# A change to a kernel

A Trainium2 kernel in Tile. Each change is traced through the code before it is run; then its result is given, and at the end why.

## The inputs

From the reference program:

~~~python
D_MODEL = 1024
BATCH = 1
SEQ = 256
DEPTH = 2
HEAD_DIM = 64
N_HEADS_A = 8
N_KV_A = 2
HPG_A = N_HEADS_A // N_KV_A
N_HEADS_B = 8
N_HEADS = N_HEADS_A + N_HEADS_B
WIDTH_A = N_HEADS_A * HEAD_DIM
WIDTH_B = N_HEADS_B * HEAD_DIM
MIX_WIDTH = WIDTH_A + WIDTH_B
KV_A = N_KV_A * HEAD_DIM
IN_SPLITS = (WIDTH_A, KV_A, KV_A, KV_A, KV_A, KV_A, KV_A, N_HEADS_A * 3, WIDTH_B, WIDTH_B, WIDTH_B)
IN_WIDTH = sum(IN_SPLITS)
CMP_LEN = 32
CMP_STRIDE = 16
CMP_HIDDEN = 256
SEL_BLOCK = 64
SEL_TOPK = 16
WIN_A = 512
NSA_QBLOCK = 64
DIL_PAIRS = ((128, 1), (512, 4), (2048, 16))
N_BUCKETS = 32
MAX_DISTANCE = 2048
D_FF = 2816
N_EXPERTS = 8
TOP_K = 2
D_FF_EXPERT = 3584
MOE_CHUNK = 256
RMS_EPS = 1e-6
NEG = -1e30
SCALE = HEAD_DIM ** -0.5
kernel_name = 'hymba_nsa_dilated_moe_trunk'
_drawn_inputs = setup_inputs
def setup_inputs(seed: int = 0) -> dict:
    key = jax.random.key(seed)
    k = jax.random.split(key, 24)
    n_dense = (DEPTH + 1) // 2
    n_moe = DEPTH // 2
    def nrm(kk, shape, scale):
        return jax.random.normal(kk, shape, jnp.float32) * scale
    def gain(kk, shape):
        return 1.0 + 0.02 * jax.random.normal(kk, shape, jnp.float32)
    return {
        'x': nrm(k[0], (BATCH, SEQ, D_MODEL), 1.0),
        'rel_bias': nrm(k[1], (N_BUCKETS, N_HEADS), 0.5),
        'attn_norm': gain(k[2], (DEPTH, D_MODEL)),
        'w_in': nrm(k[3], (DEPTH, D_MODEL, IN_WIDTH), D_MODEL ** -0.5),
        'nsa_q_norm': gain(k[4], (DEPTH, HEAD_DIM)),
        'nsa_k_norm': gain(k[5], (DEPTH, 3, HEAD_DIM)),
        'cmp_pos': nrm(k[6], (DEPTH, 2, CMP_LEN, HEAD_DIM), 0.1),
        'cmp_w1': nrm(k[7], (DEPTH, 2, CMP_LEN * HEAD_DIM, CMP_HIDDEN), (CMP_LEN * HEAD_DIM) ** -0.5),
        'cmp_b1': nrm(k[8], (DEPTH, 2, CMP_HIDDEN), 0.01),
        'cmp_w2': nrm(k[9], (DEPTH, 2, CMP_HIDDEN, HEAD_DIM), CMP_HIDDEN ** -0.5),
        'dil_q_norm': gain(k[10], (DEPTH, HEAD_DIM)),
        'dil_k_norm': gain(k[11], (DEPTH, HEAD_DIM)),
        'out_norm': gain(k[12], (DEPTH, MIX_WIDTH)),
        'w_out': nrm(k[13], (DEPTH, MIX_WIDTH, D_MODEL), MIX_WIDTH ** -0.5),
        'ffn_norm': gain(k[14], (DEPTH, D_MODEL)),
        'ffn_w_gate': nrm(k[15], (n_dense, D_MODEL, D_FF), D_MODEL ** -0.5),
        'ffn_w_up': nrm(k[16], (n_dense, D_MODEL, D_FF), D_MODEL ** -0.5),
        'ffn_w_down': nrm(k[17], (n_dense, D_FF, D_MODEL), D_FF ** -0.5),
        'router_w': nrm(k[18], (n_moe, D_MODEL, N_EXPERTS), D_MODEL ** -0.5),
        'exp_w_gate': nrm(k[19], (n_moe, N_EXPERTS, D_MODEL, D_FF_EXPERT), D_MODEL ** -0.5),
        'exp_w_up': nrm(k[20], (n_moe, N_EXPERTS, D_MODEL, D_FF_EXPERT), D_MODEL ** -0.5),
        'exp_w_down': nrm(k[21], (n_moe, N_EXPERTS, D_FF_EXPERT, D_MODEL), D_FF_EXPERT ** -0.5),
    }
def setup_inputs(seed=0):
    import zlib
    import numpy as np
    out = dict(_drawn_inputs(seed))
    spreads = {}
    factors = {'nsa_k_norm': 3.559, 'cmp_b1': 3.361, 'dil_q_norm': 2.712, 'dil_k_norm': 3.335}
    for name, (base, spread) in spreads.items():
        noise = np.random.default_rng([zlib.crc32(name.encode()), seed]).standard_normal(out[name].shape)
        drawn = base * np.exp(spread * noise) if base else spread * noise
        out[name] = jnp.asarray(drawn.astype(out[name].dtype))
    for name, factor in factors.items():
        out[name] = (out[name] * factor).astype(out[name].dtype)
    return out
~~~

## The kernel

This version passes the check below. Parts that the changes do not touch are left out, as marked.

~~~python
import math
from contextlib import ExitStack
import numpy as np
import concourse.bass as bass
import concourse.tile as tile
from concourse import mybir
from concourse._compat import with_exitstack
F32 = mybir.dt.float32
F32R = mybir.dt.float32r
I32 = mybir.dt.int32
U32 = mybir.dt.uint32
AF = mybir.ActivationFunctionType
# ... lines 13 to 16 left out
S = 256
NT = 2
D = 1024
KD = 8
L = 2
HD = 64
DFF = 2816
KFF = DFF // 128
NE = 8
FE = 3584
EPS = 1e-6
BIG = 1e30
# ... lines 29 to 49 stand in the diff
    def take_raw(self, i):
        self.load(i + 1)
        _, nk, w = self.specs[i]
        return self.raw.pop(i)[:, :nk * w].rearrange("p (k w) -> p k w", w=w)
    def take(self):
        while self.used in self.plain:
            self.used += 1
        raw = self.take_raw(self.used).rearrange("p k w -> p (k w)")
        _, nk, w = self.specs[self.used]
        self.used += 1
# ... lines 60 to 67 stand in the diff
    nc = tc.nc
    pe, act, dve, pool, sp = nc.tensor, nc.scalar, nc.vector, nc.gpsimd, nc.sync
    const = ctx.enter_context(tc.tile_pool(name="const", bufs=1))
    main = ctx.enter_context(tc.tile_pool(name="main", bufs=1))
    ps = ctx.enter_context(tc.tile_pool(name="ps", bufs=2, space=PSUM))
    dram = ctx.enter_context(tc.tile_pool(name="dram", bufs=1, space=DRAM))
    def bank(tag, bufs, name):
        return ps.tile([128, 512], F32, name=name, tag=tag, bufs=bufs)
    def mm_bank(name):
        return bank("mm", MM, name)
    def tr_bank(name):
        return bank("tr", TR, name)
    def cmp_bank(name):
        return bank("cmp", 1, name)
    def acc_bank(name):
        return bank("acc", ACC, name)
    specs, plain, w1_at = [], set(), []
# ... lines 85 to 92 left out
    for l in range(L):
        w = T["w_in"][l]
        for c0, cw in A_CHUNKS:
            cols(w, 0, 4, c0, cw)
            cols(w, 4, 4, c0, cw)
        for i, (c0, cw) in enumerate(B_CHUNKS):
# ... lines 99 to 107 left out
        for k0 in (0, 4):
            for c0 in (0, 512):
                cols(w, k0, 4, c0, 512)
        if l % 2 == 0:
            for c0, cw in FFN_CHUNKS:
                for w in (T["ffn_w_gate"][l // 2], T["ffn_w_up"][l // 2]):
                    cols(w, 0, 4, c0, cw)
                    cols(w, 4, 4, c0, cw)
            for c0 in (0, 512):
                for k0 in range(0, KFF, 4):
# ... lines 118 to 123 stand in the diff
                    for w in (T["exp_w_gate"][l // 2, e], T["exp_w_up"][l // 2, e]):
                        cols(w, 0, 4, c * 512, 512)
                        cols(w, 4, 4, c * 512, 512)
                if i > 0:
# ... lines 128 to 134 stand in the diff
    for t in range(NT):
        sp.dma_start(out=h[t], in_=T["x"][0, t * 128:(t + 1) * 128, :])
# ... lines 137 to 146 stand in the diff
    act.dma_start(out=vec1[R_ON:R_POS], in_=T["out_norm"].rearrange("l (k p) -> (l k) p", p=128))
    act.dma_start(out=vec1[R_POS:R_B1], in_=T["cmp_pos"].rearrange("l v (q r) d -> (l v q) (r d)", r=2))
    act.dma_start(out=vec1[R_B1:R_END], in_=T["cmp_b1"].rearrange("l v (u p) -> (l v u) p", p=128))
    tv1 = tr_bank("tv1")
# ... lines 151 to 156 left out
    def late_constants():
# ... lines 158 to 167 left out
        wr = const.tile([128, KD, NE], F32, name="wr")
        pool.dma_start(out=wr, in_=T["router_w"][0].rearrange("(k p) e -> p k e", p=128))
        tv2 = tr_bank("tv2")
        pe.transpose(tv2[:, :12], vec2.rearrange("p r d -> p (r d)"), ident[:12, :12])
        hg = const.tile([128, 12], F32, name="hg")
        act.activation(hg, tv2[:, :12], AF.Copy)
        qg = const.tile([128, 12], F32, name="qg")
# ... lines 175 to 182 stand in the diff
        cn = apool.tile([16, 512], F32, name="cn", tag="ns", bufs=2)
        pool.dma_start(out=cn, in_=T["c_neg"])
        b = tr_bank("bias")
        pe.matmul(b[0:16, :], relb, oh, start=True, stop=True)
        rv = apool.tile([16, 512], F32, name="rv", tag="pt", bufs=2)
        dve.scalar_tensor_tensor(out=rv, in0=b[0:16, :], scalar=-1.0, in1=cn, op0=ALU.mult, op1=ALU.add)
        sp.dma_start(out=scr, in_=rv)
# ... lines 190 to 196 left out
        for _ in range(3):
# ... lines 198 to 205 left out
    def row_rstd(src, n, name):
        ss = main.tile([128, NT], F32, name="ss", tag="ss_" + name, bufs=2)
        for t in range(NT):
            junk = main.tile([128, D], mybir.dt.bfloat16, name="junk", tag="junk")
            act.activation(junk[:, :n], src[t], AF.Square, accum_out=ss[:, t:t + 1])
        return rsqrt(mean_eps(ss, [128, NT], n, name), [128, NT], name)
    def split_psum(hi, lo, src, scale=None):
        if scale is None:
            act.activation(hi, src, AF.Copy)
            dve.tensor_tensor(out=lo, in0=src, in1=hi.bitcast(F32), op=ALU.subtract)
        else:
            act.activation(hi, src, AF.Copy, scale=scale)
            dve.scalar_tensor_tensor(out=lo, in0=src, scalar=scale, in1=hi.bitcast(F32),
                                     op0=ALU.mult, op1=ALU.subtract)
    def transpose_split(src, row, l, hi, lo, ks):
        for i in range(0, len(ks), 2):
            b = tr_bank("ut").rearrange("p (k t) -> p k t", k=2)
            for j in range(2):
                c = (i + j) * 128
                for t in range(NT):
# ... lines 226 to 238 stand in the diff
                dve.scalar_tensor_tensor(out=f, in0=y[t], scalar=scale[:, t:t + 1], in1=f, op0=ALU.mult, op1=ALU.add)
    def parts():
# ... lines 241 to 246 stand in the diff
        pe.matmul(dst, xh, wl, start=False, stop=last)
    def dense(dst, hi, lo, cw):
        for half in range(2):
            wh, wl = ws.take()
            for kk in range(4):
                k = half * 4 + kk
                for t in range(NT):
# ... lines 254 to 264 stand in the diff
            return tbl[:, hd, last:(last - n * step if last >= n * step else None):-step]
        rs = row_rstd(h, D, "h")
        pa = apool.tile([128, NT, W_A], F32, name="pa", tag="pa")
        pb = apool.tile([128, NT, 1536], F32, name="pb")
        def project(c0, cw, off=0):
# ... lines 270 to 275 left out
        def head_rstd(src, n, name, scale=None):
# ... lines 277 to 289 left out
        def norm_heads(dst, pj, c0, name, paired=False):
# ... lines 291 to 319 left out
        def branch(units, t, qt, kt, vcol, vpj, tbl, o, den):
            J = 128 * (t + 1)
            x0 = 128 * (1 - t)
            nj = t + 1
            def front(u):
                b = tr_bank("sc")
                ns = apool.tile([128, 512], F32, name="ns", tag="ns", bufs=2)
                mn = apool.tile([128, 4], F32, name="mn", tag="mn", bufs=3)
                for i, (hd, p0, qi, ki, _) in enumerate(u):
                    pe.matmul(b[:, i * J:(i + 1) * J], qt[p0:p0 + 64, qi, t * 128:(t + 1) * 128],
# ... lines 330 to 336 stand in the diff
                return u, ns
            def back(ns, k):
                b = tr_bank("pT")
                for i in range(4):
                    pe.transpose(b[:, i * 128:(i + 1) * 128], ns[:, i * 128:(i + 1) * 128], ident)
                pt = apool.tile([128, 512], F32, name="pt", tag="pt", bufs=2)
                if k % 2:
                    act.activation(pt, b, AF.Copy)
                else:
                    dve.tensor_copy(pt, b)
                return pt
            def last(u, pt):
                for i, (hd, p0, qi, ki, vc) in enumerate(u):
                    for j in range(nj):
                        c = (i * nj + j) * 128
                        pe.matmul(o[:, hd * HD:(hd + 1) * HD], pt[:, c:c + 128],
                                  vpj[:, j, vcol + vc:vcol + vc + HD], start=(j == 0), stop=(j == nj - 1))
            for k, u in enumerate(units):
                _, ns = front(u)
                last(u, back(ns, k))
# ... lines 357 to 416 left out
            th = apool.tile([128, 4, 32], F32, name="th")
# ... lines 418 to 446 left out
        def compressed(t, qt, kct, bd):
            b = [tr_bank("cs").rearrange("p (i n) -> p i n", n=128) for _ in range(2)]
            for hd in range(8):
                g, i = divmod(hd, 4)
                pe.matmul(b[g][:, i, 0:16], qt[g * 64:g * 64 + 64, i, t * 128:(t + 1) * 128],
                          kct[g * 64:g * 64 + 64, g, :], start=True, stop=True)
            cs = apool.tile([128, 8, NCMP], F32, name="cs", tag="cs")
# ... lines 454 to 460 stand in the diff
            dve.tensor_tensor(out=cs, in0=cs, in1=mn.unsqueeze(2).to_broadcast([128, 8, NCMP]), op=ALU.subtract)
            act.activation(cp[t][:, :, 0:NCMP], cs, AF.Exp, scale=-1.0)
            den = apool.tile([128, 8], F32, name="cden", tag="cden")
            dve.tensor_reduce(out=den, in_=cp[t][:, :, 0:NCMP], axis=AX.X, op=ALU.add)
            b = tr_bank("cpT")
            pe.transpose(b[:, 0:128], cp[t].rearrange("p i n -> p (i n)"), ident)
            ct = apool.tile([128, 128], F32, name="ct", tag="ct")
            act.activation(ct, b[:, 0:128], AF.Copy)
            o = acc_bank("oc")
# ... lines 470 to 477 stand in the diff
            heads_t(kt[:, 0:1], pa, 768, 1, hg[:, 3 + l * 3:4 + l * 3])
            heads_t(kt[:, 1:2], pa, 1024, 1, hg[:, 4 + l * 3:5 + l * 3])
# ... lines 480 to 484 left out
            for br, vcol in ((1, 896), (2, 1152)):
# ... lines 486 to 488 left out
                for t in range(NT):
                    n = 4 // (t + 1)
                    units = [[(g * 4 + u * n + i, g * 64, u * n + i, br - 1, g * HD) for i in range(n)]
                             for u in range(4 // n) for g in range(2)]
                    o = acc_bank("o")
                    den = apool.tile([128, 8], F32, name="den", tag="den", bufs=2)
# ... lines 495 to 502 stand in the diff
                n = 4 // (t + 1)
                units = [[(2 * (u * n + i) + r, r * 64, u * n + i, u * n + i, (2 * (u * n + i) + r) * HD)
# ... lines 505 to 527 stand in the diff
        group_a(project(*A_CHUNKS[2]))
        ra = row_rstd([oa[:, t, :] for t in range(NT)], 512, "oa")
        norm_heads(project(*B_CHUNKS[0]), pb, B_CHUNKS[0][0], "kb")
        norm_heads(project(*B_CHUNKS[1]), pb, B_CHUNKS[1][0], "qb")
        evacuate(project(*B_CHUNKS[2]), pb, *B_CHUNKS[2])
        po = main.tile([128, 8, S], F32R, name="po", tag="uhi")
# ... lines 534 to 545 stand in the diff
        th = fpool.tile([128, KFF, S], F32R, name="th")
        tl = fpool.tile([128, KFF, S], F32R, name="tl")
        def turn(c0, cw, hc):
            for f in range(0, cw // 128, 2):
                b = tr_bank("fT")
                for j in range(2):
                    for t in range(NT):
                        pe.transpose(b[:, j * S + t * 128:j * S + (t + 1) * 128],
                                     hc[:, t, (f + j) * 128:(f + j + 1) * 128], ident)
                k = c0 // 128 + f
                split_psum(th[:, k:k + 2, :].rearrange("p k t -> p (k t)"),
                           tl[:, k:k + 2, :].rearrange("p k t -> p (k t)"), b)
# ... lines 558 to 564 stand in the diff
            dense(ub, hi, lo, cw)
            hc = fpool.tile([128, NT, 512], F32, name="hc", tag="hc", bufs=2)
            for t in range(NT):
                dve.scalar_tensor_tensor(out=hc[:, t, :cw], in0=ub[t][:, :cw], scalar=rs[:, t:t + 1],
# ... lines 569 to 614 stand in the diff
        sel = mpool.tile([128, NT, NE], F32, name="sel")
        for i in range(2):
            dve.tensor_tensor(out=one[i], in0=ie, in1=per_expert(fx[:, :, i]), op=ALU.is_equal)
# ... lines 618 to 620 left out
        rb = tr_bank("rk")
        pe.matmul(rb[:, 0:NE], tri, sel[:, 0, :], start=True, stop=True)
        pe.matmul(rb[:, NE:2 * NE], ones, sel[:, 0, :], start=True, stop=False)
        pe.matmul(rb[:, NE:2 * NE], tri, sel[:, 1, :], start=False, stop=True)
        pe.matmul(rb[:, 2 * NE:3 * NE], ones, sel[:, 0, :], start=True, stop=False)
        pe.matmul(rb[:, 2 * NE:3 * NE], ones, sel[:, 1, :], start=False, stop=True)
# ... lines 627 to 641 stand in the diff
                    c = slice((k + j) * 128, (k + j + 1) * 128)
                    for t in range(NT):
                        r = so[:, t].rearrange("p i s -> p (i s)")
                        pe.matmul(b[:, j * 256:(j + 1) * 256], vh[t][:, c], r, start=(t == 0), stop=False)
# ... lines 646 to 656 stand in the diff
        dve.tensor_tensor(out=gt[:, 1, :], in0=gt[:, 1, :], in1=gt[:, 0, :], op=ALU.mult)
        gte = mpool.tile([128, NT, NE], F32, name="gte")
# ... lines 659 to 661 left out
        def place(e, so):
            b = tr_bank("pl")
            i = e % 2
            for t in range(NT):
                pe.transpose(b[:, t * 128:(t + 1) * 128], so[:, t, i, :].bitcast(F32), ident)
            for t in range(NT):
                pe.matmul(b[:, 256:257], so[:, t, i, :].bitcast(F32), gte[:, t, e:e + 1],
                          start=(t == 0), stop=(t == NT - 1))
            st = mpool.tile([128, S], F32R, name="st", tag="st", bufs=2)
            act.activation(st, b[:, 0:256], AF.Copy)
            gs = mpool.tile([128, 1], F32, name="gs", tag="gs", bufs=2)
            dve.tensor_copy(gs, b[:, 256:257])
            return st, gs
        most = mpool.tile([128, 1], F32, name="most")
        dve.tensor_reduce(out=most, in_=rb[:, 2 * NE:3 * NE], axis=AX.X, op=ALU.max)
        flag = mpool.tile([128, 1], I32, name="flag")
# ... lines 678 to 699 stand in the diff
                b = mm_bank("eg" if w == 0 else "eu")
                for half in range(2):
                    wh, wl = ws.take()
                    for kk in range(4):
                        k = half * 4 + kk
# ... lines 705 to 721 stand in the diff
            if c == 0:
                state["y"] = [acc_bank("ey") for _ in range(2)]
            y = state["y"]
            for half in range(2):
                wh, wl = ws.take()
                for kk in range(2):
                    k = half * 2 + kk
                    for n in range(2):
# ... lines 730 to 756 stand in the diff
        keep = dram.tile([128, 2 * NT, NE], F32, name="keep")
        sp.dma_start(out=keep, in_=pg.rearrange("p a t e -> p (a t) e"))
        def piece(src, nk, w):
            t = main.tile([128, 2048], F32, name="raw", tag="raw", bufs=4).rearrange("p (k w) -> p k w", w=w)
            sp.dma_start(out=t, in_=src.rearrange("e (k p) f -> p (e k) f", p=128))
            return t
        with tc.For_i(0, NE, 1) as e:
# ... lines 764 to 773 stand in the diff
                for t in range(NT):
                    pe.matmul(b[:, 0:128], vh[t][:, f], so[:, t, :], start=(t == 0), stop=False)
                    pe.matmul(b[:, 0:128], vl[t][:, f], so[:, t, :], start=False, stop=(t == NT - 1))
                act.activation(x[:, k, :], b[:, 0:128], AF.Copy, scale=gain(R_FN, l, k))
            y = [acc_bank("by") for _ in range(2)]
            for n in range(len(MOE_CHUNKS)):
                f = slice(n * 512, (n + 1) * 512)
                gu = []
                for w in ("exp_w_gate", "exp_w_up"):
                    b = mm_bank("bgu")
                    for half in range(2):
                        wt = piece(T[w][l // 2, es, half * 512:(half + 1) * 512, f], 4, 512)
                        for kk in range(4):
# ... lines 787 to 800 stand in the diff
                    wt = piece(T["exp_w_down"][l // 2, es, r0:r0 + 256, :], 2, D)
                    for kk in range(2):
                        k = half * 2 + kk
# ... lines 804 to 806 left out
            b = tr_bank("bp")
            for t in range(NT):
# ... lines 809 to 839 stand in the diff
        else:
            with tc.tile_pool(name=f"moe{l}", bufs=1) as mpool:
                moe(l, mpool, hi, lo)
def _constants():
    pack = np.zeros((128, C_END), np.float32)
# ... lines 845 to 853 stand in the diff
    scaled = np.log(np.maximum(dist, 1).astype(np.float32) / np.float32(16)) / np.float32(math.log(2048 / 16))
    large = np.minimum(16 + (scaled * np.float32(16)).astype(np.int32), 31)
    bucket = np.where(dist < 16, dist, large)
# ... lines 857 to 889 left out
~~~

## The check

Each version is built for the chip and then run in the instruction-level simulator with its race detector on. The run must end, and the outputs must be finite and agree with the reference within bounds. A version can fail by a data race, a semaphore race, a deadlock, NaN or inf, wrong values, a read of memory that it has not written, or a refusal by the build. The simulator fills memory that was never written with NaN and refuses most reads of bytes that still belong to an earlier tile. Tile gives a tile its slot at its first write; tiles of one tag take their slots in the order in which the code first writes them, while other ready work may be reordered; a deadlock over slots is found when the kernel is built. The race detector takes semaphore waits and drains, with what follows from them, as order. Queue order serves between TensorE's matmuls and transposes, except in the row-tile case below; on another engine it does not order a compute instruction's write after an earlier compute instruction's read, whatever the distance. It also counts as data races, when nothing orders them, two engines on one PSUM bank and 32-partition quadrant, reads included; two matmuls from different row tiles of one tiling mode into one bank and quadrant; and two Pool instructions in which different Q7 cores both read or both write the same 16 partitions, the cores being counted from each operand's start partition. A wait on an engine's compute instruction covers its earlier compute instructions. Most reads of SBUF or PSUM bytes last written under another tensor's name are refused, padding included.

## Change 1, to the kernel above

~~~diff
--- before.py
+++ after.py
@@ -29,21 +29,29 @@
 NCMP = 15
 W_A = 1304
 GELU_C = math.sqrt(2.0 / math.pi)
-C_ID, C_TRI, C_IOTA, C_BDM, C_FOLD, C_VALID, C_END = 0, 128, 256, 384, 392, 400, 402
+C_ID, C_TRI, C_IOTA, C_BDM, C_FOLD, C_VALID, C_END = 0, 128, 256, 386, 394, 402, 404
 R_AN, R_FN, R_ON, R_POS, R_B1, R_END = 0, 16, 32, 48, 112, 120
 W1_AFTER = 0
 MM, TR, ACC = 3, 2, 2
+EARLY = 1
+GRAIN = 1024
+N_RAW, SPARE = 4, 5
 class Weights:
     def __init__(self, nc, specs, plain, raw_pool, part_pool, n_raw, n_part):
         self.nc, self.specs, self.plain = nc, specs, plain
         self.raw_pool, self.part_pool = raw_pool, part_pool
         self.n_raw, self.n_part = n_raw, n_part
         self.raw = {}
+        self.spare = {}
         self.loaded = self.used = 0
+        self.grain = GRAIN
     def load(self, upto):
         while self.loaded < min(upto, len(self.specs)):
             src, nk, w = self.specs[self.loaded]
-            t = self.raw_pool.tile([128, 2048], F32, name="raw", tag="raw", bufs=self.n_raw)
+            if self.loaded in self.spare:
+                t = self.raw_pool.tile([128, 2048], F32, name="raw", tag=self.spare[self.loaded])
+            else:
+                t = self.raw_pool.tile([128, 2048], F32, name="raw", tag="raw", bufs=self.n_raw)
             self.nc.sync.dma_start(out=t[:, :nk * w].rearrange("p (k w) -> p k w", w=w), in_=src)
             self.raw[self.loaded] = t
             self.loaded += 1
@@ -60,8 +68,10 @@
         n = nk * w
         hi = self.part_pool.tile([128, 2048], F32R, name="whi", tag="whi", bufs=self.n_part)
         lo = self.part_pool.tile([128, 2048], F32R, name="wlo", tag="wlo", bufs=self.n_part)
-        self.nc.scalar.activation(hi[:, :n], raw, AF.Copy)
-        self.nc.vector.tensor_tensor(out=lo[:, :n], in0=raw, in1=hi[:, :n].bitcast(F32), op=ALU.subtract)
+        for c in range(0, n, self.grain):
+            f = slice(c, min(c + self.grain, n))
+            self.nc.scalar.activation(hi[:, f], raw[:, f], AF.Copy)
+            self.nc.vector.tensor_tensor(out=lo[:, f], in0=raw[:, f], in1=hi[:, f].bitcast(F32), op=ALU.subtract)
         return (hi[:, :n].rearrange("p (k w) -> p k w", w=w), lo[:, :n].rearrange("p (k w) -> p k w", w=w))
 @with_exitstack
 def trunk_kernel(ctx: ExitStack, tc: tile.TileContext, T: dict, out: bass.AP):
@@ -118,6 +128,7 @@
                     cols(T["ffn_w_down"][l // 2], k0, min(4, KFF - k0), c0, 512)
         else:
             seq = [(e, c) for e in range(NE) for c in range(len(MOE_CHUNKS))]
+            first = len(specs)
             for i in range(len(seq) + 1):
                 if i < len(seq):
                     e, c = seq[i]
@@ -128,7 +139,9 @@
                     pe_, pc = seq[i - 1]
                     for r0 in (0, 2):
                         rows(T["exp_w_down"][l // 2, pe_], pc * 4 + r0, 2)
-    ws = Weights(nc, specs, plain, main, main, 4, 3)
+    ws = Weights(nc, specs, plain, main, main, N_RAW, 3)
+    ws.spare = {i: f"x{(i - first) % (N_RAW + SPARE) - N_RAW}" for i in range(first, len(specs))
+                if (i - first) % (N_RAW + SPARE) >= N_RAW}
     h = [main.tile([128, D], F32, name=f"h{t}") for t in range(NT)]
     cc = const.tile([128, C_END], F32, name="cc")
     act.dma_start(out=cc, in_=T["c_pack"])
@@ -137,10 +150,11 @@
     ws.load(4)
     ident = cc[:, C_ID:C_ID + 128]
     tri = cc[:, C_TRI:C_TRI + 128]
-    iota = cc[:, C_IOTA:C_IOTA + 128]
+    iota = cc[:, C_IOTA:C_IOTA + NE]
+    slot = cc[:, C_IOTA + 1:C_IOTA + 129]
+    fold = cc[0:2 * NE, C_FOLD:C_FOLD + NE]
     bdm = cc[:, C_BDM:C_BDM + 8]
     valid = cc[:, C_VALID:C_VALID + 1]
-    fold = cc[:, C_FOLD:C_FOLD + 8]
     vec1 = const.tile([R_END, 128], F32, name="vec1")
     act.dma_start(out=vec1[R_AN:R_FN], in_=T["attn_norm"].rearrange("l (k p) -> (l k) p", p=128))
     act.dma_start(out=vec1[R_FN:R_ON], in_=T["ffn_norm"].rearrange("l (k p) -> (l k) p", p=128))
@@ -175,8 +189,6 @@
         dve.tensor_scalar(out=qg, in0=hg, scalar1=-(HD ** -0.5), scalar2=None, op0=ALU.mult)
         return hg, qg, relb, w2, wr
     scr = dram.tile([16, 512], F32, name="scr")
-    xp = [const.tile([128, 16, 2, 16], F32, name=f"xp{i}") for i in range(2)]
-    cp = [const.tile([128, 8, 16], F32, name=f"cp{i}") for i in range(NT)]
     def bias_rows(apool):
         oh = apool.tile([32, 512], F32, name="oh", tag="ns", bufs=2)
         pool.dma_start(out=oh, in_=T["c_onehot"])
@@ -226,13 +238,13 @@
                     pe.transpose(b[:, j, t * 128:(t + 1) * 128], src[t][:, c:c + 128], ident)
             for j in range(2):
                 split_psum(hi[:, i + j, :], lo[:, i + j, :], b[:, j, :], gain(row, l, ks[i + j]))
-    def lift(row, l, c, hi, lo):
-        ks = range(4 * c, 4 * c + 4)
-        transpose_split([h[t][:, c * 512:(c + 1) * 512] for t in range(NT)], row, l,
-                        hi[:, 4 * c:4 * c + 4, :], lo[:, 4 * c:4 * c + 4, :], ks)
-    def residual(c, y, scale=None):
+    def lift(row, l, c0, cw, hi, lo):
+        ks = range(c0 // 128, (c0 + cw) // 128)
+        k = slice(ks[0], ks[-1] + 1)
+        transpose_split([h[t][:, c0:c0 + cw] for t in range(NT)], row, l, hi[:, k, :], lo[:, k, :], ks)
+    def residual(c0, cw, y, scale=None):
         for t in range(NT):
-            f = h[t][:, c * 512:(c + 1) * 512]
+            f = h[t][:, c0:c0 + cw]
             if scale is None:
                 dve.tensor_tensor(out=f, in0=y[t], in1=f, op=ALU.add)
             else:
@@ -241,6 +253,13 @@
         hi = main.tile([128, KD, S], F32R, name="uhi", tag="uhi")
         lo = main.tile([128, KD, S], F32R, name="ulo", tag="ulo")
         return hi, lo
+    def column_groups(c, fine):
+        return [(0, 256), (256, 256)] if fine and c == 1 else [(0, 512)]
+    def out_banks(bank, cw):
+        if cw == 512:
+            return [bank("y") for _ in range(NT)]
+        b = bank("y")
+        return [b[:, t * cw:(t + 1) * cw] for t in range(NT)]
     def product3(dst, xh, xl, wh, wl, first, last):
         pe.matmul(dst, xh, wh, start=first, stop=False)
         pe.matmul(dst, xl, wh, start=False, stop=False)
@@ -254,11 +273,18 @@
                     c = slice(t * 128, (t + 1) * 128)
                     product3(dst[t][:, :cw], hi[:, k, c], lo[:, k, c], wh[:, kk, :], wl[:, kk, :],
                              k == 0, k == KD - 1)
-    def attention(l, apool, hi, lo):
-        ta = apool.tile([128, 8, 384], F32, name="ta")
-        tb = apool.tile([128, 8, 256], F32, name="tb")
+    def attention(l, apool, hi, lo, after):
+        ta = [main.tile([128, 4, 384], F32, name=f"ta{g}", tag=f"x{g}") for g in range(2)]
+        tb = main.tile([128, 8, 256], F32, name="tb", tag="x3")
+        xp = [apool.tile([128, 16, 2, 16], F32, name=f"xp{i}") for i in range(2)]
+        cp = [apool.tile([128, 8, 16], F32, name=f"cp{i}") for i in range(NT)]
+        for i in range(2):
+            pool.memset(xp[i][:, :, :, NCMP:16], 0.0)
+            pool.memset(cp[i][:, :, NCMP:16], 0.0)
         a0 = scr[:]
-        sp.dma_start(out=ta, in_=bass.AP(tensor=a0.tensor, offset=0, ap=[[1, 128], [512, 8], [1, 384]]))
+        for g in range(2):
+            sp.dma_start(out=ta[g], in_=bass.AP(tensor=a0.tensor, offset=g * 4 * 512,
+                                                ap=[[1, 128], [512, 4], [1, 384]]))
         sp.dma_start(out=tb, in_=bass.AP(tensor=a0.tensor, offset=8 * 512 + 128, ap=[[1, 128], [512, 8], [1, 256]]))
         def back_to_front(tbl, hd, x0, n, step=1):
             last = tbl.shape[-1] - 1 - x0
@@ -330,7 +356,7 @@
                               kt[p0:p0 + 64, ki, 0:J], start=True, stop=True)
                 for i, (hd, p0, qi, ki, _) in enumerate(u):
                     c = slice(i * J, (i + 1) * J)
-                    dve.tensor_tensor_reduce(ns[:, c], b[:, c], back_to_front(tbl, hd, x0, J), 1.0, 3.0e38,
+                    dve.tensor_tensor_reduce(ns[:, c], b[:, c], back_to_front(tbl[hd // 4], hd % 4, x0, J), 1.0, 3.0e38,
                                              ALU.add, ALU.min, mn[:, i:i + 1])
                     act.activation(ns[:, c], ns[:, c], AF.Exp, bias=mn[:, i:i + 1], scale=-1.0,
                                    accum_out=den[:, hd:hd + 1])
@@ -454,7 +480,7 @@
             x0 = 31 + 128 * (1 - t)
             for g in range(2):
                 c = slice(g * 4, g * 4 + 4)
-                dve.tensor_tensor(out=cs[:, c, :], in0=b[g][:, :, 0:NCMP], in1=back_to_front(ta, c, x0, NCMP, 16),
+                dve.tensor_tensor(out=cs[:, c, :], in0=b[g][:, :, 0:NCMP], in1=back_to_front(ta[g], slice(0, 4), x0, NCMP, 16),
                                   op=ALU.add)
             mn = apool.tile([128, 8], F32, name="cmn", tag="cmn")
             dve.tensor_reduce(out=mn, in_=cs, axis=AX.X, op=ALU.min)
@@ -470,8 +496,8 @@
             pe.matmul(o, ct, bd.rearrange("p i d -> p (i d)"), start=True, stop=True)
             combine(o, den, t, 0)
         def group_a(dq):
-            qt = apool.tile([128, 4, S], F32, name="qta")
-            kt = apool.tile([128, 2, S], F32, name="kta")
+            qkt = main.tile([128, 6, S], F32, name="qkta", tag="x2")
+            qt, kt = qkt[:, 0:4], qkt[:, 4:6]
             norm_heads(dq, pa, 0, "qa", paired=True)
             norm_keys()
             heads_t(qt, pa, 0, 4, qg[:, l:l + 1])
@@ -495,8 +521,8 @@
                     branch(units, t, qt, kt, vcol, pa, ta, o, den)
                     combine(o, den, t, br)
         def group_b(ob):
-            qt = apool.tile([128, 4, S], F32, name="qtb")
-            kt = apool.tile([128, 4, S], F32, name="ktb")
+            qkt = main.tile([128, 8, S], F32, name="qktb", tag="x4")
+            qt, kt = qkt[:, 0:4], qkt[:, 4:8]
             heads_t(kt, pb, 512, 4, hg[:, 10 + l:11 + l])
             heads_t(qt, pb, 0, 4, qg[:, 8 + l:9 + l])
             for t in range(NT):
@@ -505,23 +531,25 @@
                           for i in range(n)] for u in range(4 // n) for r in range(2)]
                 o = acc_bank("o")
                 den = apool.tile([128, 8], F32, name="den", tag="den", bufs=2)
-                branch(units, t, qt, kt, 1024, pb, tb, o, den)
+                branch(units, t, qt, kt, 1024, pb, (tb[:, 0:4], tb[:, 4:8]), o, den)
                 rd = apool.tile([128, 8], F32, name="rd", tag="rd", bufs=2)
                 dve.reciprocal(out=rd, in_=den)
                 dve.tensor_tensor(out=ob[:, t, :].rearrange("p (i d) -> p i d", d=HD),
                                   in0=o.rearrange("p (i d) -> p i d", d=HD),
                                   in1=rd.unsqueeze(2).to_broadcast([128, 8, HD]), op=ALU.mult)
-        def w_out(oh, ol, scale, after=None):
+        def w_out(oh, ol, scale, banks, after=None):
             for c in range(2):
                 wh, wl = ws.take()
-                y = [mm_bank("y") for _ in range(NT)]
-                for kk in range(4):
+                for g0, cw in column_groups(c, after is not None):
+                    y = out_banks(banks[c], cw)
+                    g = slice(g0, g0 + cw)
                     for t in range(NT):
-                        s = slice(t * 128, (t + 1) * 128)
-                        product3(y[t], oh[:, kk, s], ol[:, kk, s], wh[:, kk, :], wl[:, kk, :], kk == 0, kk == 3)
-                residual(c, y, scale)
-                if after is not None:
-                    after(c)
+                        for kk in range(4):
+                            s = slice(t * 128, (t + 1) * 128)
+                            product3(y[t], oh[:, kk, s], ol[:, kk, s], wh[:, kk, g], wl[:, kk, g], kk == 0, kk == 3)
+                    residual(c * 512 + g0, cw, y, scale)
+                    if after is not None:
+                        after(c * 512 + g0, cw)
         evacuate(project(*A_CHUNKS[0]), pa, *A_CHUNKS[0])
         kv = compress_load()
         evacuate(project(*A_CHUNKS[1]), pa, *A_CHUNKS[1])
@@ -534,12 +562,12 @@
         transpose_split([oa[:, t, :] for t in range(NT)], R_ON, l, po[:, 0:4], po[:, 4:8], range(4))
         ob = apool.tile([128, NT, 512], F32, name="ob", tag="o")
         group_b(ob)
-        w_out(po[:, 0:4], po[:, 4:8], ra)
+        w_out(po[:, 0:4], po[:, 4:8], ra, (mm_bank, mm_bank))
         po = apool.tile([128, 8, S], F32R, name="pob", tag="pa")
         transpose_split([ob[:, t, :] for t in range(NT)], R_ON, l, po[:, 0:4], po[:, 4:8], range(4, 8))
         rb = row_rstd([ob[:, t, :] for t in range(NT)], 512, "ob")
         hi, lo = parts()
-        w_out(po[:, 0:4], po[:, 4:8], rb, lambda c: lift(R_FN, l, c, hi, lo))
+        w_out(po[:, 0:4], po[:, 4:8], rb, (mm_bank, acc_bank), lambda c0, cw: after(c0, cw, hi, lo))
         return hi, lo
     def ffn(l, fpool, hi, lo):
         rs = row_rstd(h, D, "h")
@@ -558,7 +586,7 @@
         for c0, cw in FFN_CHUNKS:
             gb = [mm_bank("fg") for _ in range(NT)]
             dense(gb, hi, lo, cw)
-            sg = fpool.tile([128, NT, 512], F32, name="sg", tag="sg")
+            sg = main.tile([128, NT, 512], F32, name="sg", tag="x0")
             for t in range(NT):
                 act.activation(sg[:, t, :cw], gb[t][:, :cw], AF.Silu, scale=rs[:, t:t + 1])
             ub = [acc_bank("fu") for _ in range(NT)]
@@ -569,46 +597,47 @@
                                          in1=sg[:, t, :cw], op0=ALU.mult, op1=ALU.mult)
             turn(c0, cw, hc)
         hi, lo = parts()
-        for c in range(2):
-            y = [mm_bank("y") for _ in range(NT)]
-            for k in range(KFF):
-                if k % 4 == 0:
-                    wh, wl = ws.take()
-                for t in range(NT):
-                    s = slice(t * 128, (t + 1) * 128)
-                    product3(y[t], th[:, k, s], tl[:, k, s], wh[:, k % 4, :], wl[:, k % 4, :], k == 0, k == KFF - 1)
-            residual(c, y)
-            lift(R_AN, l + 1, c, hi, lo)
+        for c, bank in enumerate((mm_bank, acc_bank)):
+            groups = [(g0, cw, out_banks(bank, cw)) for g0, cw in column_groups(c, True)]
+            for k0 in range(0, KFF, 4):
+                wh, wl = ws.take()
+                for g0, cw, y in groups:
+                    g = slice(g0, g0 + cw)
+                    for t in range(NT):
+                        for k in range(k0, min(k0 + 4, KFF)):
+                            s = slice(t * 128, (t + 1) * 128)
+                            product3(y[t], th[:, k, s], tl[:, k, s], wh[:, k - k0, g], wl[:, k - k0, g],
+                                     k == 0, k == KFF - 1)
+            for g0, cw, y in groups:
+                residual(c * 512 + g0, cw, y)
+                lift(R_AN, l + 1, c * 512 + g0, cw, hi, lo)
         return hi, lo
     def moe(l, mpool, hi, lo):
-        wrs = mpool.tile([128, KD, 128], F32R, name="wrs")
-        dve.memset(wrs.bitcast(F32), 0.0)
-        split_psum(wrs[:, :, 0:NE], wrs[:, :, 64:64 + NE], wr)
+        wrs = mpool.tile([128, KD, 2 * NE], F32R, name="wrs")
+        split_psum(wrs[:, :, 0:NE], wrs[:, :, NE:2 * NE], wr)
         lt = mm_bank("lt")
-        for i, x in enumerate((hi, lo)):
-            for k in range(KD):
-                pe.matmul(lt[:, 0:S], wrs[:, k, :], x[:, k, :], start=(i + k == 0), stop=(i == 1 and k == KD - 1))
-        ls = mpool.tile([128, S], F32, name="ls")
-        act.activation(ls, lt[:, 0:S], AF.Copy)
-        lb = tr_bank("lg")
+        for k in range(KD):
+            for i, x in enumerate((hi, lo)):
+                pe.matmul(lt[0:2 * NE, 0:S], wrs[:, k, :], x[:, k, :], start=(i + k == 0), stop=(i + k == KD))
+        ls = mpool.tile([2 * NE, S], F32, name="ls")
+        act.activation(ls, lt[0:2 * NE, 0:S], AF.Copy)
+        lb = tr_bank("lg").rearrange("p (t e) -> p t e", e=NE)
         for t in range(NT):
-            pe.matmul(lb[:, t * NE:(t + 1) * NE], ls[:, t * 128:(t + 1) * 128], fold, start=True, stop=True)
-        rs = row_rstd(h, D, "h")
+            pe.matmul(lb[:, t, :], ls[:, t * 128:(t + 1) * 128], fold, start=True, stop=True)
         vh = [mpool.tile([128, D], F32R, name=f"vh{t}") for t in range(NT)]
         vl = [mpool.tile([128, D], F32R, name=f"vl{t}") for t in range(NT)]
-        for t in range(NT):
-            split_psum(vh[t], vl[t], h[t], rs[:, t:t + 1])
-        lg = mpool.tile([128, NT, NE], F32, name="lg")
+        for c in range(2):
+            for t in range(NT):
+                f = slice(c * 512, (c + 1) * 512)
+                split_psum(vh[t][:, f], vl[t][:, f], h[t][:, f])
         mx = mpool.tile([128, NT, 8], F32, name="mx")
         ix = mpool.tile([128, NT, 8], U32, name="ix")
-        dve.tensor_tensor(out=lg, in0=lb[:, 0:NT * NE].rearrange("p (t e) -> p t e", t=NT),
-                          in1=rs.unsqueeze(2).to_broadcast([128, NT, NE]), op=ALU.mult)
         for t in range(NT):
-            dve.max(out=mx[:, t, :], in_=lg[:, t, :])
-            dve.max_index(out=ix[:, t, :], in_max=mx[:, t, :], in_values=lg[:, t, :])
+            dve.max(out=mx[:, t, :], in_=lb[:, t, :])
+            dve.max_index(out=ix[:, t, :], in_max=mx[:, t, :], in_values=lb[:, t, :])
         fx = mpool.tile([128, NT, 8], F32, name="fx")
         dve.tensor_copy(fx, ix)
-        ie = iota[:, :NE].unsqueeze(1).to_broadcast([128, NT, NE])
+        ie = iota.unsqueeze(1).to_broadcast([128, NT, NE])
         def per_expert(v):
             return v.unsqueeze(2).to_broadcast([128, NT, NE])
         one = [mpool.tile([128, NT, NE], F32, name=f"one{i}") for i in range(2)]
@@ -627,15 +656,18 @@
         pos = mpool.tile([128, NT, NE], F32, name="pos")
         dve.scalar_tensor_tensor(out=pos, in0=rb[:, 0:2 * NE].rearrange("p (t e) -> p t e", t=NT), scalar=1.0, in1=sel,
                                  op0=ALU.add, op1=ALU.mult)
-        dve.tensor_scalar(out=pos, in0=pos, scalar1=-1.0, scalar2=None, op0=ALU.add)
+        rs = row_rstd(h, D, "h")
         def gather(e0):
-            so = mpool.tile([128, NT, 2, 128], F32R, name="so", tag="so", bufs=2)
+            so = mpool.tile([128, NT, 2, 128], F32R, name="so", tag="so")
             for i in range(2):
                 for t in range(NT):
-                    dve.tensor_scalar(out=so[:, t, i, :], in0=iota, scalar1=pos[:, t, e0 + i:e0 + i + 1], scalar2=None,
+                    dve.tensor_scalar(out=so[:, t, i, :], in0=slot, scalar1=pos[:, t, e0 + i:e0 + i + 1], scalar2=None,
                                       op0=ALU.is_equal)
-            xh = mpool.tile([128, KD, 256], F32R, name="xh", tag="xh", bufs=2)
-            xl = mpool.tile([128, KD, 256], F32R, name="xl", tag="xl", bufs=2)
+            if e0 % 4 == 0:
+                xh = mpool.tile([128, KD, 256], F32R, name="xh", tag="xh")
+                xl = mpool.tile([128, KD, 256], F32R, name="xl", tag="xl")
+            else:
+                xh, xl = parts()
             for k in range(0, KD, 2):
                 b = tr_bank("ga")
                 for j in range(2):
@@ -646,11 +678,19 @@
                         pe.matmul(b[:, j * 256:(j + 1) * 256], vl[t][:, c], r, start=False, stop=(t == NT - 1))
                 for j in range(2):
                     split_psum(xh[:, k + j, :], xl[:, k + j, :], b[:, j * 256:(j + 1) * 256], gain(R_FN, l, k + j))
-            held[e0] = so, xh, xl
+            b = tr_bank("rl")
+            for i in range(2):
+                for t in range(NT):
+                    pe.matmul(b[:, i:i + 1], so[:, t, i, :].bitcast(F32), rs[:, t:t + 1],
+                              start=(t == 0), stop=(t == NT - 1))
+            rl = mpool.tile([128, 2], F32, name="rl", tag="rl", bufs=2)
+            dve.tensor_copy(rl, b[:, 0:2])
+            held[e0] = so, xh, xl, rl
         held = {}
         gather(0)
         gt = mpool.tile([128, 2, NT], F32, name="gt")
         dve.tensor_tensor(out=gt[:, 1, :], in0=mx[:, :, 1], in1=mx[:, :, 0], op=ALU.subtract)
+        dve.tensor_tensor(out=gt[:, 1, :], in0=gt[:, 1, :], in1=rs, op=ALU.mult)
         act.activation(gt[:, 1, :], gt[:, 1, :], AF.Exp)
         dve.tensor_scalar(out=gt[:, 0, :], in0=gt[:, 1, :], scalar1=1.0, scalar2=None, op0=ALU.add)
         dve.reciprocal(out=gt[:, 0, :], in_=gt[:, 0, :])
@@ -678,22 +718,20 @@
         dve.tensor_scalar(out=flag, in0=most, scalar1=-128.0, scalar2=0.0, op0=ALU.add, op1=ALU.max)
         over = nc.values_load(flag[0:1, 0:1], min_val=0, max_val=128)
         def scatter(st, gs, y):
-            yh = mpool.tile([128, D], F32R, name="yh", tag="yh")
-            yl = mpool.tile([128, D], F32R, name="yl", tag="yl")
             for c in range(2):
                 f = slice(c * 512, (c + 1) * 512)
-                split_psum(yh[:, f], yl[:, f], y[c], gs)
-            for t in range(NT):
-                for c in range(2):
-                    f = slice(c * 512, (c + 1) * 512)
+                yh = mpool.tile([128, 512], F32R, name="yh", tag="yh")
+                yl = mpool.tile([128, 512], F32R, name="yl", tag="yl")
+                split_psum(yh, yl, y[c], gs)
+                for t in range(NT):
                     b = tr_bank("scat")
-                    pe.matmul(b, st[:, t * 128:(t + 1) * 128], yh[:, f], start=True, stop=False)
-                    pe.matmul(b, st[:, t * 128:(t + 1) * 128], yl[:, f], start=False, stop=True)
+                    pe.matmul(b, st[:, t * 128:(t + 1) * 128], yh, start=True, stop=False)
+                    pe.matmul(b, st[:, t * 128:(t + 1) * 128], yl, start=False, stop=True)
                     dve.tensor_tensor(out=h[t][:, f], in0=h[t][:, f], in1=b, op=ALU.add)
         seq = [(e, c) for e in range(NE) for c in range(len(MOE_CHUNKS))]
         state = {}
         def gate_up(e, c):
-            so, xh, xl = held[e - e % 2]
+            so, xh, xl, rl = held[e - e % 2]
             x0 = (e % 2) * 128
             res = []
             for w in range(2):
@@ -705,17 +743,35 @@
                         product3(b, xh[:, k, x0:x0 + 128], xl[:, k, x0:x0 + 128], wh[:, kk, :], wl[:, kk, :],
                                  k == 0, k == KD - 1)
                 if w == 0:
-                    sg = mpool.tile([128, 512], F32, name="esg", tag="esg", bufs=2)
-                    act.activation(sg, b, AF.Silu)
+                    sg = mpool.tile([128, 512], F32, name="esg", tag="esg")
+                    act.activation(sg, b, AF.Silu, scale=rl[:, e % 2:e % 2 + 1])
             hc = mpool.tile([128, 512], F32, name="ehc", tag="ehc", bufs=2)
-            dve.tensor_tensor(out=hc, in0=b, in1=sg, op=ALU.mult)
+            dve.scalar_tensor_tensor(out=hc, in0=b, scalar=rl[:, e % 2:e % 2 + 1], in1=sg, op0=ALU.mult, op1=ALU.mult)
             return hc
-        def turn(hc):
+        def gate_up_all():
+            gb = [mm_bank("eg") for _ in range(NT)]
+            dense(gb, hi, lo, 512)
+            sg = [mpool.tile([128, 512], F32, name="esg", tag=tag) for tag in ("yh", "yl")]
+            for t in range(NT):
+                act.activation(sg[t], gb[t], AF.Silu, scale=rs[:, t:t + 1])
+            ub = [acc_bank("eu") for _ in range(NT)]
+            dense(ub, hi, lo, 512)
+            hc = [mpool.tile([128, 512], F32, name="ehc", tag="ehc", bufs=2) for _ in range(NT)]
+            for t in range(NT):
+                dve.scalar_tensor_tensor(out=hc[t], in0=ub[t], scalar=rs[:, t:t + 1], in1=sg[t],
+                                         op0=ALU.mult, op1=ALU.mult)
+            return hc
+        def turn(hc, so=None):
             b = tr_bank("eT")
             for f in range(4):
-                pe.transpose(b[:, f * 128:(f + 1) * 128], hc[:, f * 128:(f + 1) * 128], ident)
-            th = mpool.tile([128, 4, 128], F32R, name="eth", tag="eth", bufs=2)
-            tl = mpool.tile([128, 4, 128], F32R, name="etl", tag="etl", bufs=2)
+                c = slice(f * 128, (f + 1) * 128)
+                if so is None:
+                    pe.transpose(b[:, c], hc[:, c], ident)
+                else:
+                    for t in range(NT):
+                        pe.matmul(b[:, c], hc[t][:, c], so[:, t, 0, :].bitcast(F32), start=(t == 0), stop=(t == NT - 1))
+            th = mpool.tile([128, 4, 128], F32R, name="eth", tag="eth")
+            tl = mpool.tile([128, 4, 128], F32R, name="etl", tag="etl")
             split_psum(th.rearrange("p f t -> p (f t)"), tl.rearrange("p f t -> p (f t)"), b)
             return th, tl
         def down(e, c, th, tl):
@@ -730,27 +786,28 @@
                         f = slice(n * 512, (n + 1) * 512)
                         product3(y[n], th[:, k, :], tl[:, k, :], wh[:, kk, f], wl[:, kk, f],
                                  c == 0 and k == 0, c == len(MOE_CHUNKS) - 1 and k == 3)
+            if c == 2:
+                state["place"] = place(e, held[e - e % 2][0])
             if c == len(MOE_CHUNKS) - 1:
-                so = held[e - e % 2][0]
-                st, gs = place(e, so)
-                scatter(st, gs, y)
+                scatter(*state["place"], y)
         prev = None
         for i, (e, c) in enumerate(seq):
             if c == 3 and e % 2 == 1 and e + 1 < NE:
                 gather(e + 1)
-            hc = gate_up(e, c)
+            early = i < EARLY
+            hc = gate_up_all() if early else gate_up(e, c)
             if prev is not None:
                 down(*prev)
-            prev = (e, c) + turn(hc)
+            prev = (e, c) + turn(hc, held[0][0] if early else None)
         down(*prev)
         def store():
             for t in range(NT):
                 sp.dma_start(out=out[0, t * 128:(t + 1) * 128, :], in_=h[t])
         store()
         with tc.If(over > 0):
-            beyond(l, mpool, pos, gte, vh, vl)
+            beyond(l, mpool, pos, gte, rs, vh, vl)
             store()
-    def beyond(l, mpool, pos, gte, vh, vl):
+    def beyond(l, mpool, pos, gte, rs, vh, vl):
         pg = mpool.tile([128, 2, NT, NE], F32, name="pg")
         dve.tensor_scalar(out=pg[:, 0], in0=pos, scalar1=-128.0, scalar2=None, op0=ALU.add)
         dve.tensor_copy(pg[:, 1], gte)
@@ -764,10 +821,17 @@
             es = bass.ds(e, 1)
             c = mpool.tile([128, 2 * NT, 1], F32, name="bc", tag="bc")
             sp.dma_start(out=c, in_=keep[:, :, es])
-            so = mpool.tile([128, NT, 128], F32R, name="bso", tag="so", bufs=2)
-            for t in range(NT):
-                dve.tensor_scalar(out=so[:, t, :], in0=iota, scalar1=c[:, t, :], scalar2=None, op0=ALU.is_equal)
-            x = mpool.tile([128, KD, 128], F32, name="bx", tag="xh", bufs=2)
+            so = mpool.tile([128, NT, 128], F32R, name="bso", tag="so")
+            for t in range(NT):
+                dve.tensor_scalar(out=so[:, t, :], in0=slot, scalar1=c[:, t, :], scalar2=None, op0=ALU.is_equal)
+            b = tr_bank("bq")
+            for i in range(2):
+                for t in range(NT):
+                    pe.matmul(b[:, i:i + 1], so[:, t, :].bitcast(F32), c[:, NT + t, :] if i == 0 else rs[:, t:t + 1],
+                              start=(t == 0), stop=(t == NT - 1))
+            gs = mpool.tile([128, 2], F32, name="bgs", tag="rl", bufs=2)
+            dve.tensor_copy(gs, b[:, 0:2])
+            x = mpool.tile([128, KD, 128], F32, name="bx", tag="xh")
             for k in range(KD):
                 b = tr_bank("bg")
                 f = slice(k * 128, (k + 1) * 128)
@@ -787,14 +851,14 @@
                             k = half * 4 + kk
                             pe.matmul(b, x[:, k, :], wt[:, kk, :], start=(k == 0), stop=(k == KD - 1))
                     gu.append(b)
-                sg = mpool.tile([128, 512], F32, name="bsg", tag="esg", bufs=2)
-                act.activation(sg, gu[0], AF.Silu)
+                sg = mpool.tile([128, 512], F32, name="bsg", tag="esg")
+                act.activation(sg, gu[0], AF.Silu, scale=gs[:, 1:2])
                 hc = mpool.tile([128, 512], F32, name="bhc", tag="ehc", bufs=2)
-                dve.tensor_tensor(out=hc, in0=gu[1], in1=sg, op=ALU.mult)
+                dve.scalar_tensor_tensor(out=hc, in0=gu[1], scalar=gs[:, 1:2], in1=sg, op0=ALU.mult, op1=ALU.mult)
                 b = tr_bank("bT")
                 for j in range(4):
                     pe.transpose(b[:, j * 128:(j + 1) * 128], hc[:, j * 128:(j + 1) * 128], ident)
-                ht = mpool.tile([128, 512], F32, name="bht", tag="eth", bufs=2)
+                ht = mpool.tile([128, 512], F32, name="bht", tag="eth")
                 act.activation(ht, b, AF.Copy)
                 for half in range(2):
                     r0 = n * 512 + half * 256
@@ -809,31 +873,23 @@
                 pe.transpose(b[:, t * 128:(t + 1) * 128], so[:, t, :].bitcast(F32), ident)
             st = mpool.tile([128, S], F32, name="bst", tag="st", bufs=2)
             act.activation(st, b[:, 0:256], AF.Copy)
-            b = tr_bank("bq")
-            for t in range(NT):
-                pe.matmul(b[:, 0:1], so[:, t, :].bitcast(F32), c[:, NT + t, :], start=(t == 0), stop=(t == NT - 1))
-            gs = mpool.tile([128, 1], F32, name="bgs", tag="gs", bufs=2)
-            dve.tensor_copy(gs, b[:, 0:1])
-            ys = mpool.tile([128, D], F32, name="bys", tag="yh")
             for m in range(2):
                 f = slice(m * 512, (m + 1) * 512)
-                act.activation(ys[:, f], y[m], AF.Copy, scale=gs)
+                ys = mpool.tile([128, 512], F32, name="bys", tag="yh")
+                act.activation(ys, y[m], AF.Copy, scale=gs[:, 0:1])
                 for t in range(NT):
                     b = tr_bank("bs")
-                    pe.matmul(b, st[:, t * 128:(t + 1) * 128], ys[:, f], start=True, stop=True)
+                    pe.matmul(b, st[:, t * 128:(t + 1) * 128], ys, start=True, stop=True)
                     dve.tensor_tensor(out=h[t][:, f], in0=h[t][:, f], in1=b, op=ALU.add)
-    for i in range(2):
-        dve.memset(xp[i][:, :, :, NCMP:16], 0.0)
-        dve.memset(cp[i][:, :, NCMP:16], 0.0)
     hi, lo = parts()
     for c in range(2):
-        lift(R_AN, 0, c, hi, lo)
+        lift(R_AN, 0, c * 512, 512, hi, lo)
     hg, qg, relb, w2, wr = late_constants()
     for l in range(L):
         with tc.tile_pool(name=f"attn{l}", bufs=1) as apool:
             if l == 0:
                 bias_rows(apool)
-            hi, lo = attention(l, apool, hi, lo)
+            hi, lo = attention(l, apool, hi, lo, lambda c0, cw, hi, lo: lift(R_FN, l, c0, cw, hi, lo))
         if l % 2 == 0:
             with tc.tile_pool(name=f"ffn{l}", bufs=1) as fpool:
                 hi, lo = ffn(l, fpool, hi, lo)
@@ -845,9 +901,9 @@
     r = np.arange(128)
     pack[:, C_ID:C_ID + 128] = np.eye(128)
     pack[:, C_TRI:C_TRI + 128] = r[:, None] < r[None, :]
-    pack[:, C_IOTA:C_IOTA + 128] = r[None, :]
+    pack[:, C_IOTA:C_IOTA + 129] = np.arange(129)[None, :]
     pack[:, C_BDM:C_BDM + 8] = 0.5 * (r[:, None] // 16 == np.arange(8)[None, :])
-    pack[:, C_FOLD:C_FOLD + 8] = r[:, None] % 64 == np.arange(8)[None, :]
+    pack[:, C_FOLD:C_FOLD + NE] = r[:, None] % NE == np.arange(NE)[None, :]
     pack[:, C_VALID] = r >= 31
     d = np.arange(512) - 255
     dist = np.maximum(d, 0)
~~~

### Trace

1. Hunks in order.
 - Constants: `C_IOTA` grows to 130 columns; `EARLY`, `GRAIN`, `N_RAW, SPARE` are new.
 - `Weights`: tags `x0`..`x4` for some raw pieces; the split runs in 1024-column grains.
 - `iota`, `slot` and `fold` become new slices of `cc`.
 - `xp`, `cp` move to `apool`, with Pool memsets.
 - `lift`, `residual`, `column_groups`, `out_banks`: columns by offset and width.
 - `attention`: `ta` is two tiles (`x0`, `x1`), `tb` is `x3`, `qkta` is `x2`, `qktb` is `x4`.
 - `w_out` with `after` and the `ffn` tail: the second half uses the `acc` banks, in two 256-column groups.
 - Router: 16 weight columns, `lb` read in PSUM, `rs` applied later.
 - `gather`: `so` and `xh`/`xl` lose `bufs=2`; every second pair uses `parts()`; a new bank `rl`.
 - `scatter`, `gate_up`, `gate_up_all`, `turn`: half-width tiles, single buffers, a dense first chunk.
 - `down`: `place` moves from chunk 6 to chunk 2.
 - `beyond`: takes `rs`; `bq` moves forward.

2. Constants. `np.arange(129)` fills columns 256..384, 385 stays zero, and `C_BDM` is 386. `slot` covers 257..384, values 1..128. `pos` is `(rank + 1) * sel`, so an unselected token holds 0 and matches no slot. In `beyond`, `pos - 128` maps ranks 128 and up to 1 and up. Old and new numbering agree.

3. Router. `stop=(i + k == KD)` holds only at k=7, i=1, since k=8 does not occur; `start` only at 0,0. `lt[0:16, 0:256]` holds high-part logits in rows 0..7 and low-part ones in 8..15. `fold` is 1 where `r % 8` equals the expert, over 16 rows, so the matmul adds the two parts. Each `lb[:, t, :]` is 8 columns. Does reading `lb` directly put two PSUM inputs into one VectorE instruction? `in_max=mx` is in SBUF, so only one is there. `rs` is positive, so the ranking is unchanged, and `gt` is multiplied by `rs` before the exponential. This closes.

4. Deferred `rs`. `vh`/`vl` hold unscaled `h`; `rl` gathers `rs` per slot by a one-hot matmul. `silu(rl*b) * (rl*b_up)` matches the old value. An empty slot has rl=0 and gives 0. The second `rl` column's start flag clears the bank's bits, but the first column's group has ended by then. The values are right.

5. Tags `x0`..`x4`. The raw tile is 2048 floats per partition. `ta[g]` is 1536, `tb` 2048, `qkta` 1536, `qktb` 2048, `sg` 1024, so each fits 8 KiB. Spare indices begin at `first + 4`, among the expert pieces, after everything of layer 1's attention in take order. The order on each tag is attention 0, `sg` (on `x0` alone), attention 1, expert pieces, so no piece precedes a user that needs it. How far ahead loads are issued rests partly on omitted lines, but a load waits only for earlier tiles.

6. `column_groups`: in `w_out` with `after`, c=1 gives two groups, each taking one `acc` bank split at 256 columns. For each t all four kk run before the next t, so each accumulation group ends before the next start flag. In `ffn`, c=1 has two banks, and each bank holds t=0 and t=1 accumulated across every k0. The loop is k0, then group, then t, then k. At k0=0, t=0 opens columns 0..255 with `start` at k=0; then t=1 issues `start` into the same bank while t=0 is unfinished. The Trainium skill's PSUM page says that a `first_mm` clears the bits of the whole bank over the quadrants written. At k0=4, t=0 column bits are then clear, so its matmul without the flag overwrites the partial sum of k=0..3.

7. Does anything save step 6? `out_banks(acc_bank, 256)` returns `b[:, t*256:(t+1)*256]` of one bank, all 128 partitions, and `start` is `k == 0` for each t. With `KFF`=22, k0 runs 0, 4, ..., 20. At k0=0, t=0 accumulates k=0..3, then t=1 clears the bits. At k0=4, t=0 with k=4 overwrites, sets the bits, and adds thereafter. The sum for t=0 loses k=0..3 in columns 512..1023 of `h[0]`: 4 of 22 slices. On a chip no error is raised, the values are finite, and the loss is far above rounding. So a wrong-value fault exists if the kernel ever runs on a chip.

8. `gather` buffers. `so` is now `tag="so"` with the pool's `bufs=1`. When is the old `so` last read? `place(e, held[e - e % 2][0])` reads it in `down` at `c == 2`. Trip by trip near expert 1: trip (1,2) ends with `prev = (1, 2)`. Trip (1,3) starts with `gather(e + 1)`, that is `gather(2)`, then `gate_up(1, 3)`, then `down(1, 2)`, which calls `place(1, held[0][0])`. So the code writes the new `so` before the old one's last read.

9. Can the scheduler move that `place` ahead of `gather(2)`? `place` writes `tr_bank("pl")`, a `tr` tile. `gather(2)` has taken four `ga` banks and one `rl` bank of the same tag earlier in the code. First writes in a tag keep code order, so `pl` waits for `ga`. The first `ga` matmul reads the new `so`; its first write needs the one `so` slot; that slot is released only after `place(1)` has read the old tile through `pl`. With `TR`=2 the loop is closed: so(2) → release of so(0) → `pl` → `ga` → so(2).

10. Other single buffers. `xh`: `gather(2)` takes `parts()`, whose `hi`/`lo` were last read by `gate_up_all` at i=0; `gather(4)` takes `xh`, last read by `gate_up(1, 6)`. Both are past. `eth`, `etl`: `down(*prev)` precedes the next `turn`, so the old tiles are read first; `esg` is last read in the `gate_up` that writes it. `yh`/`yl` as `esg` in `gate_up_all` are finished before the first `scatter`. These close.

11. Space: `xp`, `cp` leave `const`, several double buffers go, and five 8 KiB tags come in place of per-pool tiles. The total rests on omitted allocations and cannot be formed.

12. Weighing. Step 6 gives wrong values on a chip, but only in a run. Step 9 is a cycle over slots that holds for every schedule and is found when the kernel is built, so it is met first. The forecast is a deadlock at build.

Verdict before the run: it deadlocks (chance of passing: 3 in 100).

### Result

The version deadlocked.

~~~text
DeadlockException: Deadlock detected!
Tile so_6266 (needed by I-6267, InstTensorScalarPtr from kernel.py::664) is waiting for a slot of tag 'so' (without tag= or offset=, a tile's tag is its name) of pool 'moe1' (bufs=1); all of that tag's slots are held by so_4766.
Tile ehc_6695 (needed by I-6696, InstTensorScalarPtr from kernel.py::749) is waiting for a slot of tag 'ehc' (without tag= or offset=, a tile's tag is its name) of pool 'moe1' (bufs=2); all of that tag's slots are held by ehc_6416, ehc_6560.
Tile whi_6719 (needed by I-6721, InstActivation from kernel.py::73) is waiting for a slot of tag 'whi' (without tag= or offset=, a tile's tag is its name) of pool 'main' (bufs=3); all of that tag's slots are held by whi_6564, whi_6584, whi_6699.
Tile raw_6925 (needed by I-6926, InstDMACopy from kernel.py::55) is waiting for a slot of tag 'raw' (without tag= or offset=, a tile's tag is its name) of pool 'main' (bufs=4); all of that tag's slots are held by raw_6717, raw_6852, raw_6882, raw_6902.
Tile raw_6945 (needed by I-6946, InstDMACopy from kernel.py::55) is waiting for a slot of tag 'x0' of pool 'main' (bufs=1); all of that tag's slots are held by raw_6747.
Tile raw_6967 (needed by I-6968, InstDMACopy from kernel.py::55) is waiting for a slot of tag 'x1' of pool 'main' (bufs=1); all of that tag's slots are held by raw_6767.
Tile raw_6987 (needed by I-6988, InstDMACopy from kernel.py::55) is waiting for a slot of tag 'x2' of pool 'main' (bufs=1); all of that tag's slots are held by raw_6790.
Tile raw_7041 (needed by I-7042, InstDMACopy from kernel.py::55) is waiting for a slot of tag 'x3' of pool 'main' (bufs=1); all of that tag's slots are held by raw_6810.
Tile raw_7061 (needed by I-7062, InstDMACopy from kernel.py::55) is waiting for a slot of tag 'x4' of pool 'main' (bufs=1); all of that tag's slots are held by raw_6832.
If the tiles on a line above must be live at the same time, raise bufs= for their tag or give some of them another tag.
[cut]
~~~

## Trying a fix

Steps 8 and 9 found this deadlock: so_6266, the selection tile of gather(2), waits for the one slot of tag 'so', which so_4766, that of gather(0), holds. The ehc, whi, raw and x0 to x4 lines are waits behind it; the message is cut. Step 6's start-flag fault is mended too.

~~~diff
--- before.py
+++ after.py
@@ -599,16 +599,14 @@
         hi, lo = parts()
         for c, bank in enumerate((mm_bank, acc_bank)):
-            groups = [(g0, cw, out_banks(bank, cw)) for g0, cw in column_groups(c, True)]
+            y = out_banks(bank, 512)
             for k0 in range(0, KFF, 4):
                 wh, wl = ws.take()
-                for g0, cw, y in groups:
-                    g = slice(g0, g0 + cw)
-                    for t in range(NT):
-                        for k in range(k0, min(k0 + 4, KFF)):
-                            s = slice(t * 128, (t + 1) * 128)
-                            product3(y[t], th[:, k, s], tl[:, k, s], wh[:, k - k0, g], wl[:, k - k0, g],
-                                     k == 0, k == KFF - 1)
-            for g0, cw, y in groups:
-                residual(c * 512 + g0, cw, y)
+                for t in range(NT):
+                    for k in range(k0, min(k0 + 4, KFF)):
+                        s = slice(t * 128, (t + 1) * 128)
+                        product3(y[t], th[:, k, s], tl[:, k, s], wh[:, k - k0, :], wl[:, k - k0, :],
+                                 k == 0, k == KFF - 1)
+            for g0, cw in column_groups(c, True):
+                residual(c * 512 + g0, cw, [b[:, g0:g0 + cw] for b in y])
                 lift(R_AN, l + 1, c * 512 + g0, cw, hi, lo)
         return hi, lo
@@ -787,5 +785,5 @@
                         product3(y[n], th[:, k, :], tl[:, k, :], wh[:, kk, f], wl[:, kk, f],
                                  c == 0 and k == 0, c == len(MOE_CHUNKS) - 1 and k == 3)
-            if c == 2:
+            if c == 1:
                 state["place"] = place(e, held[e - e % 2][0])
             if c == len(MOE_CHUNKS) - 1:
~~~

`place(1)` now runs in `down(1, 1)`, in trip (1, 2), before `gather(2)` in trip (1, 3); pairs 2 and 4 follow alike. `st` and `gs` live one trip longer, within two buffers. In the second half each `ffn` output row block has its own `acc` bank, so one start flag opens it, while residual and lift keep 256-column groups. No tile is added. The SBUF total, resting on left-out lines, and races hidden by the deadlock remain the risk. Chance of passing: 80 in 100.

The patched version passed the check.

The run confirms that the patched version builds and passes. The patch cures the deadlock: the last read of the old `so` now precedes `gather(2)`. Neither hunk was run alone, so the run does not show what the `ffn` hunk mends by itself, nor was the patched version run on a chip. It gives up the 256-column matmul groups in the `ffn` tail, and with them the chance to start the first `residual` before the second group's last matmuls. `residual` and `lift` keep the groups.

## Why change 1 failed

First writes within one tag keep code order, by the statement of the check, so a blocked `ga` bank also holds back the `pl` bank behind it. Before the change `place` came after `gather` too, but `bufs=2` on `so` protected it. The slot shortage is read from the message; the `tr` link is not printed there, but follows from the code and that order of first writes.

The second fault has its own rule, from the Trainium skill's PSUM page: a start flag clears the written-bits of the whole bank over the quadrants written. Before the change each t had its own bank.

On a chip. The build stops while the instructions are being ordered, so no program exists and nothing reaches a chip.

The trace in hindsight. Steps 8 and 9 decided it and hold. The message confirms the `so` shortage; the `tr` link follows from the code and the order of first writes. The claim in the try that the other tags' waits stand behind it fits the code, and the passing run agrees, but the message does not rank its lines.

Steps 6 and 7 name a second fault, which follows from the rule; it was not run, since the build stopped first. The patched version does not have it: `y = out_banks(bank, 512)` gives each t its own bank.

Steps 5 and 11 rested partly on left-out lines. The patched version passes with the tags `x0` to `x4` and the buffer cuts in place, so the space does fit.

To carry over. When a tag is cut to one buffer, find the last read of the old tile in a software-pipelined loop and check that it stands in the code before the next tile's first write, or that nothing it needs, neither data nor a slot of a shared tag such as a PSUM bank tag, waits for that write. When accumulation groups share a PSUM bank and a 32-partition quadrant, check that each group ends before the next one's start flag.
